# A change to a kernel

A Trainium2 kernel in raw Bass. Each change is traced through the code before it is run; then its result is given, and at the end why.

## The inputs

From the reference program:

~~~python
D_MODEL = 1024
BATCH = 1
SEQ = 256
DEPTH = 1
ATTN_HEAD_DIM = 64
ATTN_Q_HEADS = 16
ATTN_KV_HEADS = 2
ATTN_GROUP = ATTN_Q_HEADS // ATTN_KV_HEADS
ATTN_WIDTH = ATTN_Q_HEADS * ATTN_HEAD_DIM
ATTN_KV_WIDTH = ATTN_KV_HEADS * ATTN_HEAD_DIM
WINDOW = 128
ATTN_BLOCK = 128
HGRN_EXPAND = 128
HGRN_HEADS = D_MODEL // HGRN_EXPAND
HGRN_K = HGRN_EXPAND
HGRN_V = D_MODEL // HGRN_HEADS
HGRN_KEY_WIDTH = HGRN_HEADS * HGRN_K
HGRN_WIDTH = HGRN_HEADS * HGRN_V
CHUNK = 64
FFN_HIDDEN = -(-(8 * D_MODEL) // (3 * 256)) * 256
EPS = 1e-6
NEG_INF = -1e30
IN_SPLITS = (ATTN_WIDTH, ATTN_KV_WIDTH, ATTN_KV_WIDTH,
             HGRN_KEY_WIDTH, HGRN_KEY_WIDTH, HGRN_WIDTH, HGRN_WIDTH,
             D_MODEL, D_MODEL)
IN_WIDTH = sum(IN_SPLITS)
D_MIX = D_MODEL
SSD_WIDTH = D_MIX // 2
ATTN_WIDTH_2 = D_MIX - SSD_WIDTH
SSD_HEAD_DIM = 64
SSD_HEADS = SSD_WIDTH // SSD_HEAD_DIM
SSD_GROUPS = 2
SSD_HPG = SSD_HEADS // SSD_GROUPS
SSD_STATE = 128
SSD_CONV = 4
SSD_CHUNK = CHUNK
def setup_inputs(seed=0):
    out = dict(first_inputs(seed))
    for name, value in second_inputs(seed + 1).items():
        if name != "x":
            out[name + "_2"] = value
    return out
def setup_inputs(seed=0):
    import zlib
    import numpy as np
    out = dict(_drawn_inputs(seed))
    spreads = {}
    factors = {'b_in': 5.032,
     'attn_sinks': 8.0,
     'hgrn_lb_logits': 8.0,
     'hgrn_norm_g': 3.268,
     'norm_mix_w_2': 2.731,
     'ssd_conv_b_2': 8.0,
     'ssd_norm_w_2': 3.632,
     'norm_ffn_w_2': 3.052,
     'd_skip_2': 21.665}
    for name, (base, spread) in spreads.items():
        noise = np.random.default_rng([zlib.crc32(name.encode()), seed]).standard_normal(out[name].shape)
        drawn = base * np.exp(spread * noise) if base else spread * noise
        out[name] = __import__('jax').numpy.asarray(drawn.astype(out[name].dtype))
    for name, factor in factors.items():
        out[name] = (out[name] * factor).astype(out[name].dtype)
    return out
~~~

## The kernel

This version passes the check below. Parts that the changes do not touch are left out, as marked.

~~~python
from contextlib import ExitStack
import concourse.bass as bass
from concourse import mybir
F32 = mybir.dt.float32
F32R = mybir.dt.float32r
BF16 = mybir.dt.bfloat16
U32 = mybir.dt.uint32
ACT = mybir.ActivationFunctionType
ALU = mybir.AluOpType
AX_X = mybir.AxisListType.X
P = 128
D = 1024
KD = D // P
T = 256
TB = T // P
DH = 64
C = 64
FF = 2816
# ... lines 19 to 21 left out
NRAW, NHL = 4, 3
AHEAD = NHL - 1
KP = 4
W = 512
PAR = {}
NPAR = 0
for _name, _n in (("norm_mix_g", 8), ("b_in", 58), ("lb0", 8), ("lb1", 8), ("hgrn_norm_g", 8),
                  ("norm_ffn_g", 8), ("c", 8), ("norm_mix_w_2", 8), ("b_ada", 48),
                  ("conv_w", 32), ("conv_b", 8), ("d_skip", 4), ("ssd_norm_w", 4), ("norm_ffn_w_2", 8),
                  ("ffn_conv_w", 132), ("sinks", 16), ("dt_bias", 8), ("a_log", 8)):
    PAR[_name] = (NPAR, _n)
    NPAR += _n
def cm_tiles(bank=0):
    return [("cm", bank + m, m * P) for m in range(4)]
def tm_tiles(off, width, bank=2):
    return [("tm", bank + j, off, width, j) for j in range(TB)]
def group(weights, segments, tiles, evac, operand, kblocks=KD, kbase=0):
    head = kblocks % KP
    parts = [(0, head)] * (head > 0) + [(k, KP) for k in range(head, kblocks, KP)]
    return dict(w=weights, seg=segments, tiles=tiles, evac=evac, act=operand, parts=parts, kbase=kbase)
# ... lines 42 to 49 stand in the diff
    GROUPS[f"down{_i}"] = group("w_ffn_down", [(_i * W, W)], tm_tiles(0, W, 4 - 2 * _i), "DD", "Z", KF)
    GROUPS[f"oo{_i}"] = group("w_out_2", [(_i * W, W)], tm_tiles(0, W, 2 - 2 * _i), "DD", "PY")
    GROUPS[f"dd{_i}"] = group("w_down_2", [(_i * W, W)], tm_tiles(0, W, 4 - 2 * _i), "DD", "Z", KF)
GROUPS["kv"] = group("w_in", [(1024, 256)], [("cm", 0, 0)] + tm_tiles(128, 128), "ADD", "P1")
NF = FF // 256
for _i in range(NF):
    GROUPS[f"f{_i}"] = group(("w_ffn_gate", "w_ffn_up"), [(_i * 256, 256), (_i * 256, 256)], cm_tiles(), "AADD", "P1")
    GROUPS[f"u{_i}"] = group("w_up_2", [(_i * 256, 256), (FF + _i * 256, 256)], cm_tiles(_i % 2 * 4), "AAAA", "P1")
for _name, _c in (("z", 0), ("xs", 512), ("bc", 1024), ("q2", 1544), ("k2", 2056)):
    GROUPS[_name] = group("w_in_2", [(_c, W)], cm_tiles(), "AAAA", "P1")
GROUPS["v2"] = group("w_in_2", [(2568, W)], tm_tiles(0, W), "DD", "P1")
UNITS = [(1, 0, 0, 8, 1), (1, 0, 8, 8, 1), (1, 1, 0, 4, 2), (1, 1, 4, 4, 2), (1, 1, 8, 4, 2), (1, 1, 12, 4, 2),
# ... lines 62 to 69 stand in the diff
NSUM = 64
GATE_OF = {1: 0, 3: 1}
LATER = {("out1", 1): 1, ("down1", 5): 2, ("oo1", 1): 3}
NORM_OF = {"q0": 0, "f0": 1, "xs": 2, "u0": 3}
# ... lines 74 to 78 left out
def timeline():
# ... lines 80 to 83 left out
    def gemm(name, *after, only=None):
        parts = len(GROUPS[name]["parts"])
        for i in range(parts) if only is None else (only,):
            tl.append(("panel", name, i))
            tl.extend(later)
            later.clear()
            if (name, i) in WITH_ADA:
                tl.append(("ada", next(ada)))
            if i == parts - 1:
                tl.extend(before_evac.get(name, []))
                tl.append(("evac", name))
                if name.rstrip("0123456789") in ("f", "u", "xs", "bc", "hf"):
                    later.append(("tail", name))
            if i < len(after):
                tl.extend(after[i])
# ... lines 99 to 125 left out
    for i in range(NF):
        gemm(f"f{i}", [("ada_sum", f"f{i}")] * (f"f{i}" in SUM_AT), [])
    gemm("down0", [], [("ada_sum", "down0")])
# ... lines 129 to 139 stand in the diff
    for i in range(NF):
        gemm(f"u{i}")
    gemm("dd0")
# ... lines 143 to 145 left out
def build(nc, IN, out):
    TL = timeline()
    panels = [(e[1], e[2]) for e in TL if e[0] == "panel"]
    PIDX = {p: i for i, p in enumerate(panels)}
# ... lines 150 to 155 left out
    SIDX = {s: i for i, s in enumerate(stream)}
    slot_loads, landed = [0] * NRAW, []
    for i, (kind, q) in enumerate(stream):
        slot_loads[i % NRAW] += 16 * (i >= AHEAD) * (len(GROUPS[panels[q][0]]["seg"]) if kind == "w" else 1)
        landed.append(slot_loads[i % NRAW])
    with ExitStack() as ctx:
        on = Signals()
        on.a_exp = ctx.enter_context(nc.semaphore("a_exp"))
        on.abc_psum = ctx.enter_context(nc.semaphore("abc_psum"))
        on.ada_done = ctx.enter_context(nc.semaphore("ada_done"))
        on.ada_psum = ctx.enter_context(nc.semaphore("ada_psum"))
        on.adt = ctx.enter_context(nc.semaphore("adt"))
        on.bm_psum = ctx.enter_context(nc.semaphore("bm_psum"))
        on.cb = ctx.enter_context(nc.semaphore("cb"))
        on.cb_psum = ctx.enter_context(nc.semaphore("cb_psum"))
        on.consts = ctx.enter_context(nc.semaphore("consts"))
        on.conv0 = ctx.enter_context(nc.semaphore("conv0"))
        on.conv_done = ctx.enter_context(nc.semaphore("conv_done"))
        on.dsink = ctx.enter_context(nc.semaphore("dsink"))
        on.dt_abs = ctx.enter_context(nc.semaphore("dt_abs"))
        on.dt_e = ctx.enter_context(nc.semaphore("dt_e"))
        on.dt_ln = ctx.enter_context(nc.semaphore("dt_ln"))
        on.dt_psum = ctx.enter_context(nc.semaphore("dt_psum"))
        on.dtw_hi = ctx.enter_context(nc.semaphore("dtw_hi"))
        on.dtw_lo = ctx.enter_context(nc.semaphore("dtw_lo"))
        on.dve_step = ctx.enter_context(nc.semaphore("dve_step"))
        on.esink = ctx.enter_context(nc.semaphore("esink"))
        on.evac_act = ctx.enter_context(nc.semaphore("evac_act"))
        on.evac_dve = ctx.enter_context(nc.semaphore("evac_dve"))
        on.ext_done = ctx.enter_context(nc.semaphore("ext_done"))
        on.ext_out = ctx.enter_context(nc.semaphore("ext_out"))
        on.g_done = ctx.enter_context(nc.semaphore("g_done"))
        on.hE1 = ctx.enter_context(nc.semaphore("hE1"))
        on.hE2 = ctx.enter_context(nc.semaphore("hE2"))
        on.hE3 = ctx.enter_context(nc.semaphore("hE3"))
        on.hE4 = ctx.enter_context(nc.semaphore("hE4"))
        on.hE5 = ctx.enter_context(nc.semaphore("hE5"))
        on.hKk = ctx.enter_context(nc.semaphore("hKk"))
        on.hKp = ctx.enter_context(nc.semaphore("hKp"))
        on.hQp = ctx.enter_context(nc.semaphore("hQp"))
        on.hQq = ctx.enter_context(nc.semaphore("hQq"))
        on.hS = ctx.enter_context(nc.semaphore("hS"))
        on.h_final = ctx.enter_context(nc.semaphore("h_final"))
        on.hat = ctx.enter_context(nc.semaphore("hat"))
        on.hat_psum = ctx.enter_context(nc.semaphore("hat_psum"))
        on.hb_done = ctx.enter_context(nc.semaphore("hb_done"))
        on.hdl = ctx.enter_context(nc.semaphore("hdl"))
        on.hdm = ctx.enter_context(nc.semaphore("hdm"))
        on.hf_log = ctx.enter_context(nc.semaphore("hf_log"))
        on.hfin = ctx.enter_context(nc.semaphore("hfin"))
        on.hk_done = ctx.enter_context(nc.semaphore("hk_done"))
        on.hkt = ctx.enter_context(nc.semaphore("hkt"))
        on.hkt_psum = ctx.enter_context(nc.semaphore("hkt_psum"))
        on.hkv_psum = ctx.enter_context(nc.semaphore("hkv_psum"))
        on.hq_done = ctx.enter_context(nc.semaphore("hq_done"))
        on.hs_done = ctx.enter_context(nc.semaphore("hs_done"))
        on.hsh = ctx.enter_context(nc.semaphore("hsh"))
        on.in_R2 = ctx.enter_context(nc.semaphore("in_R2"))
        on.in_brow = ctx.enter_context(nc.semaphore("in_brow"))
        on.in_dtw = ctx.enter_context(nc.semaphore("in_dtw"))
        on.in_par = ctx.enter_context(nc.semaphore("in_par"))
        on.in_rel = ctx.enter_context(nc.semaphore("in_rel"))
        on.in_x = [ctx.enter_context(nc.semaphore(f"in_x{b}")) for b in range(4)]
        on.lb_diff = ctx.enter_context(nc.semaphore("lb_diff"))
        on.lb_sig = ctx.enter_context(nc.semaphore("lb_sig"))
        on.c_silu = ctx.enter_context(nc.semaphore("c_silu"))
        on.merged = ctx.enter_context(nc.semaphore("merged"))
        on.mh = ctx.enter_context(nc.semaphore("mh"))
        on.mixed = ctx.enter_context(nc.semaphore("mixed"))
        on.negmax = ctx.enter_context(nc.semaphore("negmax"))
        on.o_bcast = ctx.enter_context(nc.semaphore("o_bcast"))
        on.o_psum = ctx.enter_context(nc.semaphore("o_psum"))
        on.o_sq = ctx.enter_context(nc.semaphore("o_sq"))
        on.out_left = ctx.enter_context(nc.semaphore("out_left"))
        on.out_right = ctx.enter_context(nc.semaphore("out_right"))
        on.panel_done = ctx.enter_context(nc.semaphore("panel_done"))
        on.pool_step = ctx.enter_context(nc.semaphore("pool_step"))
        on.probs = ctx.enter_context(nc.semaphore("probs"))
        on.pt_done = ctx.enter_context(nc.semaphore("pt_done"))
        on.pt_psum = ctx.enter_context(nc.semaphore("pt_psum"))
        on.pv_psum = ctx.enter_context(nc.semaphore("pv_psum"))
        on.rt_done = ctx.enter_context(nc.semaphore("rt_done"))
        on.rd_done = ctx.enter_context(nc.semaphore("rd_done"))
        on.scores_done = ctx.enter_context(nc.semaphore("scores_done"))
        on.seg = ctx.enter_context(nc.semaphore("seg"))
        on.seg_exp = ctx.enter_context(nc.semaphore("seg_exp"))
        on.sig_part = ctx.enter_context(nc.semaphore("sig_part"))
# ... lines 243 to 247 left out
        on.sy = ctx.enter_context(nc.semaphore("sy"))
        on.sy_psum = ctx.enter_context(nc.semaphore("sy_psum"))
        on.tile_done = ctx.enter_context(nc.semaphore("tile_done"))
# ... lines 251 to 255 left out
        on.uh_done = ctx.enter_context(nc.semaphore("uh_done"))
        on.ur_zero = ctx.enter_context(nc.semaphore("ur_zero"))
        on.w_hi = ctx.enter_context(nc.semaphore("w_hi"))
        on.w_lo = ctx.enter_context(nc.semaphore("w_lo"))
# ... lines 260 to 268 left out
        on.gate_done = ctx.enter_context(nc.semaphore("gate_done"))
        on.in_bias = ctx.enter_context(nc.semaphore("in_bias"))
# ... lines 271 to 276 stand in the diff
        on.pre_done = ctx.enter_context(nc.semaphore("pre_done"))
        on.s2_done = ctx.enter_context(nc.semaphore("s2_done"))
# ... lines 279 to 281 left out
        on.aks = ctx.enter_context(nc.semaphore("aks"))
        on.pn = ctx.enter_context(nc.semaphore("pn"))
        on.o_gain = ctx.enter_context(nc.semaphore("o_gain"))
        on.o_ln = ctx.enter_context(nc.semaphore("o_ln"))
        on.o_r = ctx.enter_context(nc.semaphore("o_r"))
        on.yln = ctx.enter_context(nc.semaphore("yln"))
# ... lines 288 to 291 left out
        on.yT_done = ctx.enter_context(nc.semaphore("yT_done"))
        on.yTh = ctx.enter_context(nc.semaphore("yTh"))
        on.yrt = ctx.enter_context(nc.semaphore("yrt"))
# ... lines 295 to 297 left out
        on.yz = ctx.enter_context(nc.semaphore("yz"))
# ... lines 299 to 325 left out
        def sb(name, shape, dt=F32):
            return ctx.enter_context(nc.sbuf_tensor(name, shape, dt))
# ... lines 328 to 353 left out
        aQ, aK, aKS, aV = scr(0, KD, T), scr(8, T), scr(66, T), scr(9, TB, P)
# ... lines 355 to 358 left out
        hQ, hK, hB, T1, T2 = scr(38, 4, T), scr(42, 4, T), scr(46, 4, T), scr(50, 4, T), scr(54, 4, T)
        hV, hG = scr(58, TB, 512), scr(62, 4, T)
# ... lines 361 to 363 left out
        sY, sZ, sT = scr(34, 4, T), scr(38, 4, T), scr(42, 4, T)
        q2, k2, v2, R2 = scr(46, 4, T), scr(50, 4, T), scr(58, TB, 512), scr(62, 8, T)
# ... lines 366 to 375 left out
        CL, M0, M1, SL, OL, J = (sb(n, [P, P]) for n in ("CL", "M0", "M1", "SL", "OL", "J"))
        UT = sb("UT", [P, P], BF16)
        reset = sb("reset", [P, T], BF16)
        R0, R1, Ra, Rb = (sb(n, [P, TB]) for n in ("R0", "R1", "Ra", "Rb"))
        dtrow = scr(58, T)[0:8]
        XS, YS, S2, pre = sb("XS", [P, 2, TB]), sb("YS", [P, 2, TB]), sb("S2", [P, TB]), sb("pre", [P, TB])
        fetch, fetch2 = sb("fetch", [P, 1]), sb("fetch2", [P, 1])
        acc0, acc1 = sb("acc0", [P, W]), sb("acc1", [P, W])
        brow = sb("brow", [P, D])
        GATE = ((acc0[:], acc1[:]), (brow[:, 0:W], brow[:, W:D]))
        ACC = [acc0[:], acc1[:]] + [scr(28 + 2 * i, W) for i in range(8)] + [brow[:, 0:W], brow[:, W:D]]
        eps, negb = sb("eps", [P, 1]), sb("negb", [P, 8])
# ... lines 388 to 396 left out
        ps = ctx.enter_context(nc.psum_tensor("ps", [P, 8, 512], F32))
        ysum, rb = ps[:, 7, 0:T], ps[:, 7, T:2 * T]
# ... lines 399 to 403 left out
        pt67 = ps[:, 6:8, :].rearrange("p b n -> p (b n)")
        def pc(name, i=0, n=1):
# ... lines 406 to 412 stand in the diff
                return on.yT_done, NU1
# ... lines 414 to 420 stand in the diff
                return on.z_ready, NF + k // 2 + 1
            return on.u_ready, 8 * ("q0", "f0", "xs", "u0").index(name) + k + 1
# ... lines 423 to 496 left out
        def _(pool):
# ... lines 498 to 538 left out
            for e in TL:
                if e[0] == "hprep" and e[2] == 2:
                    pool.wait_ge(on.hE3, e[1] + 1)
                    pool.wait_ge(on.hQp, e[1] + 1)
                    pool.tensor_tensor(hQ, hQ, T2, ALU.mult).then_inc(on.hQq, 1)
                elif e[0] == "hprep" and e[2] == 3:
                    if e[1]:
                        pool.wait_ge(on.o_psum, 2 * e[1])
                    else:
                        pool.wait_ge(on.aks, 2)
                        pool.wait_ge(on.dtw_lo, 1)
                        pool.wait_ge(on.pv_psum, NU1)
                    pool.memset(hAT, 0.0).then_inc(on.hat_zero, 1)
        @block.scalar
        def _(act):
            def split_hi(q):
                i = SIDX["w", q]
                nk = GROUPS[panels[q][0]]["parts"][panels[q][1]][1]
                wd = sum(w for _, w in GROUPS[panels[q][0]]["seg"])
                act.wait_ge(on.raw[i % NRAW], landed[i])
                if q >= NHL:
                    act.wait_ge(*USED[q - NHL])
                nc.scalar.activation(wH[:, q % NHL, 0:nk, 0:wd], raw[:, i % NRAW, 0:nk, 0:wd], ACT.Copy).then_inc(on.w_hi, 1)
# ... lines 562 to 567 stand in the diff
                else:
                    act.wait_ge(on.in_x[2 * i + j], 16)
# ... lines 570 to 582 left out
            def root(n, j):
# ... lines 584 to 586 left out
                else:
                    act.wait_ge(on.sq_done, 4 * n + 3 + j)
                nc.scalar.activation(R0[:, j:j + 1], S2[:, j:j + 1] if n == 2 else XS[:, 1, j:j + 1], ACT.Sqrt,
                                     scale=1.0 / D, bias=pre[:, j:j + 1]).then_inc(on.rt_done, 1)
            def norm(n):
                nc.scalar.activation(fetch[:], eps[:], ACT.Sqrt)
                if n == 0:
                    for j in range(TB):
                        square(0, 0, j)
                for j in range(TB):
                    square(n, 1, j)
# ... lines 598 to 607 left out
                nc.scalar.activation(rbs, rb, ACT.Copy).then_inc(on.rb_copy, 1)
                if n in GATE_OF:
                    g = GATE_OF[n]
                    act.wait_ge(on.gate_psum, g + 1)
                    for i in range(2):
                        nc.scalar.activation(GATE[g][i], ps[:, 2 * g + i, :], ACT.Copy).then_inc(on.gate_done, 1)
                for k in range(KD):
                    if n == 0 and 0 < k < 4:
# ... lines 616 to 623 stand in the diff
                    else:
                        nc.scalar.activation(p1H[:, k], TMP[:, k], ACT.Identity,
                                             bias=shift(n, k)).then_inc(on.uh_done, 1)
                if n == 2:
                    act.wait_ge(on.sum_final, 1)
                    nc.scalar.activation(Ra[:], Ra[:], ACT.Sqrt, scale=1.0 / D, bias=eps[:, 0:1]).then_inc(on.rt_final, 1)
            def evac(name):
                g = name.rstrip("0123456789")
                i = int(name[len(g):] or 0)
                def each(dst, f, **kw):
                    for m, t in enumerate(GROUPS[name]["tiles"]):
                        if GROUPS[name]["evac"][m] == "A":
                            act.wait_ge(on.tile_done, TILE[name, m])
                            bias = {a: b(m) if callable(b) else b for a, b in kw.items()}
                            nc.scalar.activation(dst(m), ps[:, t[1], 0:T], f, **bias).then_inc(on.evac_act, 1)
# ... lines 639 to 644 stand in the diff
                    each(lambda m: G[:, 4 * i + m], ACT.Sigmoid, bias=lambda m: pc("b_in", b0 + 4 * i + m))
                elif g == "hq":
# ... lines 647 to 649 left out
                    for m in range(4):
                        act.wait_ge(on.tile_done, TILE[name, m])
                        nc.scalar.activation(SQ[i][:, m], ps[:, m, 0:T], ACT.Sigmoid,
                                             bias=pc("b_in", 10 + 4 * i + m)).then_inc(on.sig_part, 1)
                        nc.scalar.activation(hQ[:, m], ps[:, m, 0:T], ACT.Identity,
                                             bias=pc("b_in", 10 + 4 * i + m)).then_inc(on.evac_act, 1)
                elif g == "hf":
                    act.wait_ge(on.hq_done, i + 1)
                    if i:
# ... lines 659 to 667 stand in the diff
                        act.wait_ge(on.hfin, 2 * i)
                    each(lambda m: hG[:, m], ACT.Sigmoid, bias=lambda m: pc("b_in", 34 + 4 * i + m))
# ... lines 670 to 717 left out
            for e in TL:
# ... lines 719 to 739 left out
                elif k == "setup":
                    act.wait_ge(on.in_dtw, 16)
                    nc.scalar.activation(dtH[:], dtw, ACT.Copy).then_inc(on.dtw_hi, 1)
# ... lines 743 to 748 stand in the diff
                        act.wait_ge(on.pt_psum, u)
                    scale = 0.125 if kind == 1 else 1.0
# ... lines 751 to 753 left out
                    if kind == 1:
                        act.wait_ge(on.dsink, u + 1)
                        nc.scalar.activation(ES[:, u % 2, 0:nh], DS[:, u % 2, 0:nh], ACT.Exp).then_inc(on.esink, 1)
# ... lines 757 to 763 left out
                elif k == "pv":
                    u = e[1]
                    kind, n, h0, nh, nk = UNITS[u]
# ... lines 767 to 769 left out
                elif k == "hprep":
                    s = e[1]
                    if e[2] == 0:
                        act.wait_ge(on.hdm, s + 1)
                        nc.scalar.activation(T2, T1, ACT.Exp).then_inc(on.hE1, 1)
                    elif e[2] == 1:
                        act.wait_ge(on.hE1, s + 1)
                        nc.scalar.activation(T1, T1, ACT.Exp, scale=-1.0).then_inc(on.hE2, 1)
                    elif e[2] == 2:
                        act.wait_ge(on.hQp, s + 1)
                        nc.scalar.activation(T2, hB, ACT.Exp).then_inc(on.hE3, 1)
                        nc.scalar.activation(E5[:], hB[:, :, C - 1:T:C], ACT.Exp).then_inc(on.hE5, 1)
                    else:
                        act.wait_ge(on.hdl, s + 1)
                        nc.scalar.activation(T1, T1, ACT.Exp).then_inc(on.hE4, 1)
                        if s:
                            nc.scalar.activation(fetch[:], eps[:], ACT.Sigmoid)
                elif k == "hA":
                    s = e[1]
                    act.wait_ge(on.hkt_psum, s + 1)
                    for j in range(TB):
                        nc.scalar.activation(hKT[:, j], ps[:, 5 + j, :], ACT.Copy).then_inc(on.hkt, 1)
                elif k == "hC":
                    s = e[1]
                    for j in range(TB):
                        act.wait_ge(on.o_psum, 2 * s + j + 1)
                        v = ps[:, 4 + 3 * j, :].rearrange("p (h n) -> p h n", h=4)
                        nc.scalar.activation(T1[:, :, j * P:(j + 1) * P], v, ACT.Copy)
                        nc.scalar.activation(T2[:, :, j * P:(j + 1) * P], v, ACT.Square).then_inc(on.o_sq, 1)
                elif k == "hD":
                    s = e[1]
                    nc.scalar.activation(fetch[:], eps[:], ACT.Ln)
                    act.wait_ge(on.o_bcast, s + 1)
                    for i in range(2):
                        nc.scalar.activation(T2[:, 2 * i:2 * i + 2].rearrange("p h n -> p (h n)"), ps[:, 5 + i, :], ACT.Ln,
                                             scale=1.0 / P, bias=eps[:, 0:1]).then_inc(on.o_ln, 1)
                    for i in range(2):
# ... lines 807 to 812 stand in the diff
                    for i in range(2):
                        act.wait_ge(on.hfin, 2 * s + i + 1)
                        nc.scalar.activation(pyH[:, 4 * s + 2 * i:4 * s + 2 * i + 2], YF[s][:, 2 * i:2 * i + 2],
                                             ACT.Copy).then_inc(on.hsh, 1)
                elif k == "merge":
                    for kk in range(4 * e[1], 4 * e[1] + 4):
# ... lines 819 to 829 stand in the diff
                    for t in range(4):
                        act.wait_ge(on.yz, t + 1)
                        nc.scalar.activation(sT[:, t], sY[:, t], ACT.Square).then_inc(on.ysq, 1)
                elif k == "ysum":
                    nc.scalar.activation(fetch[:], eps[:], ACT.Ln)
                    act.wait_ge(on.yss, 1)
                    nc.scalar.activation(sT[:, 0], ysum, ACT.Ln, scale=1.0 / 512, bias=eps[:, 0:1]).then_inc(on.yln, 1)
                    act.wait_ge(on.yln, 1)
                    nc.scalar.activation(sT[:, 0], sT[:, 0], ACT.Exp, scale=-0.5).then_inc(on.yrt, 1)
                elif k == "snorm":
                    for t in range(4):
                        act.wait_ge(on.ytmp, t + 1)
                        nc.scalar.activation(pyH[:, t], sY[:, t], ACT.Copy).then_inc(on.snh, 1)
                elif k == "store":
                    for j in range(TB):
                        act.wait_ge(on.rd_done, 8 + j + 1)
                        act.wait_ge(on.hg_done, j + 1)
                        nc.scalar.activation(OUT[:, j, half(0)], HG[:, j, half(0)], ACT.Copy,
                                             scale=R1[:, j:j + 1]).then_inc(on.out_left, 1)
        @block.vector
        def _(dve):
# ... lines 851 to 856 left out
            def tt(o, a, b, op):
                return v.tensor_tensor(o, a, b, op)
            def stt(o, a, s, b, op0, op1):
                return v.scalar_tensor_tensor(out=o, in0=a, scalar=s, in1=b, op0=op0, op1=op1)
            def split_lo(q):
                i = SIDX["w", q]
                nk = GROUPS[panels[q][0]]["parts"][panels[q][1]][1]
                wd = sum(w for _, w in GROUPS[panels[q][0]]["seg"])
                dve.wait_ge(on.w_hi, q - AHEAD + 1)
                tt(wL[:, q % NHL, 0:nk, 0:wd], raw[:, i % NRAW, 0:nk, 0:wd],
                       wH[:, q % NHL, 0:nk, 0:wd].bitcast(F32), ALU.subtract).then_inc(on.w_lo, 1)
            def first_lo(q, k, n, last):
# ... lines 869 to 874 stand in the diff
                    step(stt(pre[:], XS[:, 0, :], EPS, YS[:, 0, :], ALU.mult, ALU.add))
                    v.tensor_scalar(pre[:], pre[:], 1.0 / D, EPS * EPS, ALU.mult, ALU.add).then_inc(on.pre_done, 1)
                else:
                    dve.wait_ge(on.sq_done, 4 * n + 2)
                    v.tensor_scalar(pre[:], XS[:, 0, :], 1.0 / D, EPS, ALU.mult, ALU.add).then_inc(on.pre_done, 1)
# ... lines 880 to 886 left out
            def read_ada(where):
                a, count = SUM_AT[where]
# ... lines 889 to 893 left out
            def norm(n):
# ... lines 895 to 907 left out
                def low(k):
                    dve.wait_ge(on.uh_done, 8 * n + k + 1)
                    if n < 2:
                        tt(p1L[:, k], TMP[:, k], p1H[:, k].bitcast(F32), ALU.subtract).then_inc(on.u_ready, 1)
                    else:
                        stt(p1L[:, k], TMP[:, k], shift(n, k), p1H[:, k].bitcast(F32), ALU.add,
                            ALU.subtract).then_inc(on.u_ready, 1)
# ... lines 915 to 918 left out
                for k in range(KD):
# ... lines 920 to 926 stand in the diff
                    elif n == 0 and k == 5:
# ... lines 928 to 936 stand in the diff
                    tt(Ra[:], XS[:, 0, :], XS[:, 1, :], ALU.add).then_inc(on.sum_final, 1)
            def evac(name):
                g = name.rstrip("0123456789")
                i = int(name[len(g):] or 0)
# ... lines 941 to 949 stand in the diff
                        tt(aV[:, j], ps[:, 2 + j, 0:P], vrow, ALU.add).then_inc(on.evac_dve, 1)
                elif g == "hq":
                    dve.wait_ge(on.evac_act, EV[name, 3][1])
                    tt(hQ, hQ, SQ[i], ALU.mult).then_inc(on.hq_done, 1)
                elif g == "hf":
                    dve.wait_ge(on.lb_sig, 2)
                    for h in range(4):
                        dve.wait_ge(on.evac_act, EV[name, h][1])
                        v.tensor_scalar(hK[:, h], T2[:, h], oml[:, 4 * i + h:4 * i + h + 1], None,
                                        ALU.mult).then_inc(on.hk_done, 1)
                elif g == "hi":
                    if i:
# ... lines 962 to 968 stand in the diff
                        tt(GA[:, 4 * i + m], ps[:, m, 0:T], GA[:, 4 * i + m], ALU.mult).then_inc(on.evac_dve, 1)
                elif g == "bh":
                    for m in range(4):
                        dve.wait_ge(on.tile_done, TILE[name, m])
                        tt(GB[:, 4 * i + m], ps[:, 4 * i + m, 0:T], GB[:, 4 * i + m], ALU.mult).then_inc(on.evac_dve, 1)
                        dve.wait_ge(on.evac_dve, EV[name, m][1])
                        tt(GA[:, 4 * i + m], GB[:, 4 * i + m], GA[:, 4 * i + m], ALU.add).then_inc(on.mixed, 1)
# ... lines 976 to 1046 left out
            for e in TL:
# ... lines 1048 to 1098 left out
                elif k == "scores":
                    u = e[1]
                    kind, n, h0, nh, nk = UNITS[u]
# ... lines 1102 to 1110 left out
                    v.tensor_scalar(NM[:, pu, 0:nh], RM[:, pu, 0:nh], -1.0, None, ALU.mult).then_inc(on.negmax, 1)
                    dve.wait_ge(on.negmax, u + 1)
# ... lines 1113 to 1121 stand in the diff
                        step(tt(SU[:, u % 2, 0:nh], SU[:, u % 2, 0:nh], ES[:, u % 2, 0:nh], ALU.add))
                    step(v.reciprocal(RD[:, u % 2, 0:nh], SU[:, u % 2, 0:nh]))
                    p = PR.rearrange("p (h b) n -> p h (b n)", h=nh)
                    tt(p, p, RD[:, u % 2, 0:nh].unsqueeze(2).broadcast_to([P, nh, nk * P]), ALU.mult).then_inc(on.pn, 1)
                elif k == "pv":
                    u = e[1]
                    kind, n, h0, nh, nk = UNITS[u]
# ... lines 1129 to 1265 left out
                    def low(t):
                        dve.wait_ge(on.snh, t + 1)
                        tt(pyL[:, t], sY[:, t], pyH[:, t].bitcast(F32), ALU.subtract).then_inc(on.snorm_done, 1)
# ... lines 1269 to 1279 left out
        def _(pe):
# ... lines 1281 to 1306 left out
            def ada_sum(where):
                a, count = SUM_AT[where]
# ... lines 1309 to 1315 left out
            def panel(name, part):
                q = PIDX[name, part]
                g = GROUPS[name]
                k0, nk = g["parts"][part]
# ... lines 1320 to 1326 stand in the diff
                        st = part == 0 and k == 0 and x == 0
                        en = final and k == nk - 1 and x == 2
# ... lines 1329 to 1331 left out
                        else:
                            last = mm(ps[:, t[1], 0:t[3]], at_[:, k0 + k, t[4] * P:(t[4] + 1) * P],
                                      wt[:, slot, k, t[2]:t[2] + t[3]], start=st, stop=en)
# ... lines 1335 to 1349 stand in the diff
                                pe.wait_ge(*operand_ready(name, KP + k))
# ... lines 1351 to 1364 stand in the diff
                else:
                    for m, t in enumerate(g["tiles"]):
# ... lines 1367 to 1374 stand in the diff
                if not final:
                    last.then_inc(on.panel_done, 1)
            pe.wait_ge(on.pool_step, 5)
            for e in TL:
# ... lines 1379 to 1408 left out
                elif k == "scores" and e[1] < 8 or k == "scores_mm":
                    u = e[1]
                    kind, n, h0, nh, nk = UNITS[u]
                    if u:
                        pe.wait_ge(on.probs, u)
                    if kind == 1:
                        pe.wait_ge(on.consts, 1)
                        pe.wait_ge(*EV["q1", 3])
                        pe.wait_ge(on.aks, 2)
                    else:
                        pe.wait_ge(*EV["q2", 3])
                        pe.wait_ge(*EV["k2", 3])
                        pe.wait_ge(on.in_R2, 16)
                        pe.wait_ge(on.seg, 2)
# ... lines 1423 to 1441 left out
                elif k == "pt":
                    u = e[1]
                    pe.wait_ge(on.pn, u + 1)
                    if u:
# ... lines 1446 to 1455 stand in the diff
                elif k == "pv":
                    u = e[1]
                    kind, n, h0, nh, nk = UNITS[u]
                    pe.wait_ge(on.pt_done, u + 1)
                    if kind == 1:
                        pe.wait_ge(*EV["kv", 2])
                    else:
                        pe.wait_ge(*EV["v2", 1])
# ... lines 1464 to 1472 left out
                elif k == "hA":
# ... lines 1474 to 1476 left out
                    if s == 0:
# ... lines 1478 to 1485 stand in the diff
                                t0 = j * P + c * C
                                last = mm(ps[C * c:C * c + C, 4, (4 * j + h) * C:(4 * j + h + 1) * C],
# ... lines 1488 to 1570 left out
                elif k == "sY":
                    g = e[1]
                    pe.wait_ge(on.g_done, g + 1)
                    if g:
                        pe.wait_ge(on.sy, 2 * g)
                    for hh in range(4):
                        h = 4 * g + hh
                        o = ps[C * (hh % 2):C * (hh % 2) + C, 7, (hh // 2) * T:(hh // 2 + 1) * T]
                        mm(o, XD[:, 0, h * DH:(h + 1) * DH], SG[:, hh, 0:T], start=True, stop=False)
# ... lines 1580 to 1586 stand in the diff
                    last.then_inc(on.yss, 1)
INPUTS = ["x", "w_in", "b_in", "w_branch_attn", "w_branch_hgrn", "w_out", "w_ffn_gate", "w_ffn_up", "w_ffn_down",
# ... lines 1589 to 1621 left out
~~~

## The check

Each version is built for the chip and then run in the instruction-level simulator with its race detector on. The run must end, and the outputs must be finite and agree with the reference within bounds. A version can fail by a data race, a semaphore race, a deadlock, NaN or inf, wrong values, a read of memory that it has not written, or a refusal by the build. The simulator fills memory that was never written with NaN and refuses most reads of bytes that still belong to an earlier tile.

## Change 1, to the kernel above

~~~diff
--- before.py
+++ after.py
@@ -42,8 +42,8 @@
 GROUPS = {}
 for _i in range(2):
     for _name, _c in (("q", 0), ("hq", 1280), ("hf", 2304), ("hg", 4352), ("ga", 5376), ("gb", 6400)):
-        GROUPS[f"{_name}{_i}"] = group("w_in", [(_c + _i * W, W)], cm_tiles(4 * _i if _name == "q" else 0), "AAAA", "P1")
-    GROUPS[f"hi{_i}"] = group("w_in", [(3328 + _i * W, W)], tm_tiles(0, W), "DD", "P1")
+        GROUPS[f"{_name}{_i}"] = group("w_in", [(_c + _i * W, W)], cm_tiles(4 * _i if _name in ("q", "hf", "hg") else 0), "AAAA", "P1")
+    GROUPS[f"hi{_i}"] = group("w_in", [(3328 + _i * W, W)], tm_tiles(0, W, 2 - 2 * _i), "DD", "P1")
     GROUPS[f"ba{_i}"] = group("w_branch_attn", [(_i * W, W)], cm_tiles(), "DDDD", "PY")
     GROUPS[f"bh{_i}"] = group("w_branch_hgrn", [(_i * W, W)], cm_tiles(4 * _i), "DDDD", "PY")
     GROUPS[f"out{_i}"] = group("w_out", [(_i * W, W)], tm_tiles(0, W, 2 * _i), "DD", "P1")
@@ -62,8 +62,8 @@
          (2, 0, 0, 8, 1), (2, 1, 0, 4, 2), (2, 1, 4, 4, 2)]
 NU1 = 6
 WITH_ADA = [(_n, 0) for _n in ("ga0", "hq0", "hq1", "hf1")]
-WITH_ADA += [(f"f{_i}", 0) for _i in range(1, NF)]
-WITH_ADA += [("down0", _i) for _i in range(1, 6)] + [("down1", _i) for _i in range(5)]
+WITH_ADA += [(f"f{_i}", 0) for _i in range(1, NF)] + [("f4", 1), ("f8", 1)]
+WITH_ADA += [("down0", _i) for _i in range(1, 6)] + [("down1", _i) for _i in range(3)]
 ADA_COL = (4, 5, 6, 7, 8, 9, 0, 1, 2, 3, 10, 11)
 SUM_AT = {"f3": (2, 1), "f5": (3, 1), "f7": (4, 1), "f9": (5, 1), "down0": (6, 1), "norm": (7, 3)}
 SUMS = list(SUM_AT)
@@ -129,11 +129,11 @@
     gemm("down1", [], [], [("squares", 2)], [], [], [("norm", 2)])
     gemm("xs", [("h_final",)], [("dt",)])
     gemm("bc", [("dt_turn",)])
-    gemm("q2", [], [("xdt",), ("sA", 0)])
-    gemm("k2", [("sY", 0), ("sA", 1)], [("sY", 1), ("scores", 6)])
-    gemm("v2", [("pt", 6)], [("scores", 7), ("pv", 6)])
-    gemm("z", [("pt", 7)], [("pv", 7), ("yz",), ("scores_mm", 8), ("ysum",), ("snorm",), ("scores", 8)])
-    gemm("oo0", [("pt", 8)], only=0)
+    gemm("z", [], [("xdt",), ("sA", 0)])
+    gemm("q2", [("sY", 0), ("sA", 1)], [("sY", 1), ("yz",)])
+    gemm("k2", [("ysum",)], [("snorm",), ("scores", 6)])
+    gemm("v2", [("pt", 6), ("scores", 7)], [("pv", 6), ("scores_mm", 8), ("pt", 7), ("scores", 8)])
+    gemm("oo0", [("pv", 7), ("pt", 8)], only=0)
     gemm("oo1", [("pv", 8)], only=0)
     gemm("oo0", only=1)
     gemm("oo1", [], [("norm", 3)], only=1)
@@ -271,6 +271,8 @@
         on.in_w0 = [ctx.enter_context(nc.semaphore(f"in_w0{k}")) for k in range(KP)]
         on.in_w1 = [ctx.enter_context(nc.semaphore(f"in_w1{k}")) for k in range(2)]
         on.first_hi = ctx.enter_context(nc.semaphore("first_hi"))
+        on.later_hi = ctx.enter_context(nc.semaphore("later_hi"))
+        on.later_lo = ctx.enter_context(nc.semaphore("later_lo"))
         on.first_lo = ctx.enter_context(nc.semaphore("first_lo"))
         on.in_gain = ctx.enter_context(nc.semaphore("in_gain"))
         on.mod_done = ctx.enter_context(nc.semaphore("mod_done"))
@@ -406,7 +408,7 @@
             return par[:, PAR[name][0] + i:PAR[name][0] + i + n]
         FIRST_USE = ("q0", "ba0", "bh0", "out0", "f0", "down0", "xs", "oo0", "u0", "dd0")
         OPND = {"P1": (p1H, p1L), "PY": (pyH, pyL), "Z": (zH, zL)}
-        def operand_ready(name, k):
+        def operand_ready(name, k, j=1):
             if name[:3] == "out":
                 return on.merged, k + 1
             if name[:2] == "ba":
@@ -414,7 +416,7 @@
             if name[:2] == "bh":
                 return on.hs_done, k // 2 + 1
             if name[:2] == "oo":
-                return (on.snorm_done, k + 1) if k < 4 else (on.yT_done, 9)
+                return (on.snorm_done, k + 1) if k < 4 else (on.yT_done, 8 + k // 6 if j else 7)
             if name[:4] == "down":
                 return on.z_ready, k // 2 + 1
             if name[:2] == "dd":
@@ -562,6 +564,14 @@
             def first_hi(q, k, n):
                 act.wait_ge((on.in_w1 if q else on.in_w0)[k // n], 16)
                 nc.scalar.activation(wH[:, q, k:k + n, :], raw[:, q, k:k + n, :], ACT.Copy).then_inc(on.first_hi, 1)
+            def later_hi(n, k):
+                q = AHEAD + next(PIDX[p] for p in LATER if LATER[p] == n)
+                i = SIDX["w", q]
+                if k == 0:
+                    act.wait_ge(on.raw[i % NRAW], landed[i])
+                    act.wait_ge(*USED[q - NHL])
+                nc.scalar.activation(wH[:, q % NHL, k:k + 1, :], raw[:, i % NRAW, k:k + 1, :],
+                                     ACT.Copy).then_inc(on.later_hi if k < KP - 1 else on.w_hi, 1)
             def square(n, i, j):
                 if n:
                     act.wait_ge(*EV[f"{RES[n]}{i}", j])
@@ -616,8 +626,8 @@
                         first_hi(0, k, 1)
                     elif n == 0 and k in (4, 5):
                         first_hi(1, 2 * k - 8, 2)
-                    elif n and k == 4:
-                        split_hi(AHEAD + next(PIDX[p] for p in LATER if LATER[p] == n))
+                    elif n and k < KP:
+                        later_hi(n, k)
                     act.wait_ge(on.tmp_done, 8 * n + k + 1)
                     if n < 2:
                         nc.scalar.activation(p1H[:, k], TMP[:, k], ACT.Copy).then_inc(on.uh_done, 1)
@@ -639,6 +649,10 @@
                 if g == "q" and name in ("q0", "q1"):
                     each(lambda m: aQ[:, 4 * i + m], ACT.Identity, bias=lambda m: pc("b_in", 4 * i + m))
                 elif name == "kv":
+                    act.wait_ge(on.tile_done, TILE[name, 0])
+                    for b in range(2):
+                        nc.scalar.activation(aKS[C * b:C * b + C], ps[C - C * b:P - C * b, 0, 0:T], ACT.Identity,
+                                             bias=pc("b_in", 8)[C - C * b:P - C * b]).then_inc(on.aks, 1)
                     each(lambda m: aK, ACT.Identity, bias=lambda m: pc("b_in", 8))
                 elif g in ("ga", "gb"):
                     b0, G = (42, GA) if g == "ga" else (50, GB)
@@ -659,9 +673,9 @@
                         act.wait_ge(on.hfin, 2 * i)
                     for m in range(4):
                         act.wait_ge(on.tile_done, TILE[name, m])
-                        nc.scalar.activation(T1[:, m], ps[:, m, 0:T], ACT.Sigmoid,
+                        nc.scalar.activation(T1[:, m], ps[:, 4 * i + m, 0:T], ACT.Sigmoid,
                                              bias=pc("b_in", 18 + 4 * i + m)).then_inc(on.sig_part, 1)
-                        nc.scalar.activation(T2[:, m], ps[:, m, 0:T], ACT.Sigmoid, scale=-1.0,
+                        nc.scalar.activation(T2[:, m], ps[:, 4 * i + m, 0:T], ACT.Sigmoid, scale=-1.0,
                                              bias=negb[:, 4 * i + m:4 * i + m + 1]).then_inc(on.evac_act, 1)
                 elif g == "hg":
                     if i:
@@ -743,6 +757,7 @@
                 elif k == "scores":
                     u = e[1]
                     kind, n, h0, nh, nk = UNITS[u]
+                    nc.scalar.activation(fetch[:], eps[:], ACT.Exp)
                     act.wait_ge(on.negmax, u + 1)
                     act.wait_ge(on.scores_done, u + 1)
                     if u:
@@ -807,6 +822,8 @@
                         act.wait_ge(on.o_ln, 2 * s + i + 1)
                         nc.scalar.activation(T2[:, 2 * i:2 * i + 2], T2[:, 2 * i:2 * i + 2], ACT.Exp,
                                              scale=-0.5).then_inc(on.o_r, 1)
+                    if s == 0:
+                        nc.scalar.activation(fetch[:], eps[:], ACT.Sigmoid)
                 elif k == "hsplit":
                     s = e[1]
                     act.wait_ge(*USED[PIDX["ba1", 1]])
@@ -819,11 +836,13 @@
                         act.wait_ge(on.mixed, kk + 1)
                         nc.scalar.activation(p1H[:, kk], GA[:, kk], ACT.Copy).then_inc(on.mh, 1)
                 elif k == "dt_turn":
+                    nc.scalar.activation(fetch[:], eps[:], ACT.Exp)
                     act.wait_ge(on.dt_abs, 1)
                     nc.scalar.activation(DE[:], DA[:], ACT.Exp).then_inc(on.dt_e, 1)
                     act.wait_ge(on.dt_e, 1)
                     nc.scalar.activation(DE[:], DE[:], ACT.Ln, bias=1.0).then_inc(on.dt_ln, 1)
                 elif k == "sA":
+                    nc.scalar.activation(fetch[:], eps[:], ACT.Exp)
                     act.wait_ge(on.seg, e[1] + 1)
                     nc.scalar.activation(SG, SG, ACT.Exp).then_inc(on.seg_exp, 1)
                 elif k == "yz":
@@ -869,6 +888,12 @@
                 dve.wait_ge(on.first_hi, k + 1 if q == 0 else KP + k // n + 1)
                 tt(wL[:, q, k:k + n, :], raw[:, q, k:k + n, :], wH[:, q, k:k + n, :].bitcast(F32),
                    ALU.subtract).then_inc(on.w_lo if last else on.first_lo, 1)
+            def later_lo(n, k):
+                q = AHEAD + next(PIDX[p] for p in LATER if LATER[p] == n)
+                i = SIDX["w", q]
+                dve.wait_ge(*((on.later_hi, 3 * n - 1) if k == 0 else (on.w_hi, q - AHEAD + 1)))
+                tt(wL[:, q % NHL, k:k + 2, :], raw[:, i % NRAW, k:k + 2, :], wH[:, q % NHL, k:k + 2, :].bitcast(F32),
+                   ALU.subtract).then_inc(on.w_lo if k else on.later_lo, 1)
             def before(n):
                 if n == 2:
                     dve.wait_ge(on.ysq_done, 2)
@@ -920,7 +945,7 @@
                     if k in (4, 6, 7):
                         dve.wait_ge(on.ut_psum, 3 * n + {4: 1, 6: 2, 7: 3}[k])
                     stt(TMP[:, k], un(k), gain(n, k), rbs, ALU.mult, ALU.mult).then_inc(on.tmp_done, 1)
-                    if k and (n == 0 or k != 4):
+                    if k:
                         low(k - 1)
                     if n == 0 and 0 < k < 4:
                         first_lo(0, k, 1, k == 3)
@@ -928,9 +953,8 @@
                         first_lo(1, 0, 2, False)
                     elif n == 0 and k == 6:
                         first_lo(1, 2, 2, True)
-                    elif n and k == 3:
-                        low(3)
-                        split_lo(AHEAD + next(PIDX[p] for p in LATER if LATER[p] == n))
+                    elif n and k in (5, 7):
+                        later_lo(n, k // 2 * 2 - 4)
                 low(KD - 1)
                 if n == 2:
                     dve.wait_ge(on.sq_done, 12)
@@ -941,9 +965,6 @@
                 if name in ("q0", "q1", "q2"):
                     return
                 if name == "kv":
-                    dve.wait_ge(on.evac_act, EV[name, 0][1])
-                    for b in range(2):
-                        v.tensor_copy(aKS[C * b:C * b + C], aK[C - C * b:P - C * b]).then_inc(on.aks, 1)
                     dve.wait_ge(on.in_brow, 32)
                     for j in range(TB):
                         dve.wait_ge(on.tile_done, TILE[name, 1 + j])
@@ -962,7 +983,7 @@
                         dve.wait_ge(on.o_psum, 2 * i)
                     for j in range(TB):
                         dve.wait_ge(on.tile_done, TILE[name, j])
-                        tt(hV[:, j], ps[:, 2 + j, :], brow[:, i * W:(i + 1) * W], ALU.add).then_inc(on.evac_dve, 1)
+                        tt(hV[:, j], ps[:, GROUPS[name]["tiles"][j][1], :], brow[:, i * W:(i + 1) * W], ALU.add).then_inc(on.evac_dve, 1)
                 elif g == "ba":
                     for m in range(4):
                         dve.wait_ge(on.tile_done, TILE[name, m])
@@ -1113,9 +1134,6 @@
                     if kind == 1:
                         tt(two(DS), two(NM), sinks, ALU.add).then_inc(on.dsink, 1)
                         dve.wait_ge(on.dsink, u + 1)
-                elif k == "pt":
-                    u = e[1]
-                    kind, n, h0, nh, nk = UNITS[u]
                     dve.wait_ge(on.probs, u + 1)
                     if kind == 1:
                         dve.wait_ge(on.esink, u + 1)
@@ -1320,7 +1338,7 @@
                 aH, aL = OPND[g["act"]]
                 slot = q % NHL
                 final = part == len(g["parts"]) - 1
-                if q > 1:
+                if q > 1 and not (part == 1 and name in NORM_OF):
                     pe.wait_ge(on.w_lo, SIDX["w", q] + 1)
                 def product(t, k):
                     for x, (wt, at_) in enumerate(((wH, aH), (wH, aL), (wL, aH))):
@@ -1335,15 +1353,18 @@
                     return last
                 if (name, part) in (("f0", 0), ("u0", 0)):
                     pe.wait_ge(on.gate_done, 2 if name == "f0" else 4)
+                if (name, part) == ("hf1", 0):
+                    pe.wait_ge(on.o_ln, 2)
                 if (name, part) == ("bh1", 0):
                     pe.wait_ge(on.o_ln, 4)
-                if (name, part) == ("q0", 1):
-                    pe.wait_ge(on.first_lo, KP)
+                if part == 1 and name in NORM_OF:
+                    n = NORM_OF[name]
+                    pe.wait_ge(*((on.later_lo, n) if n else (on.first_lo, KP)))
                     for k in range(2):
                         pe.wait_ge(*operand_ready(name, KP + k))
                         for t in g["tiles"]:
                             last = product(t, k)
-                    pe.wait_ge(on.w_lo, 2)
+                    pe.wait_ge(on.w_lo, SIDX["w", q] + 1)
                     for t in g["tiles"]:
                         for k in range(2, 4):
                             if t is g["tiles"][0]:
@@ -1351,14 +1372,13 @@
                             last = product(t, k)
                         last.then_inc(on.tile_done, 1)
                 elif part == 0 and name in FIRST_USE:
-                    for m, t in enumerate(g["tiles"]):
-                        if (name, m) in BANKFREE:
-                            pe.wait_ge(*BANKFREE[name, m])
                     for k in range(nk):
                         pe.wait_ge(*operand_ready(name, k))
                         if q == 0:
                             pe.wait_ge(*((on.first_lo, k + 1) if k < 3 else (on.w_lo, 1)))
-                        for t in g["tiles"]:
+                        for m, t in enumerate(g["tiles"]):
+                            if k == 0 and (name, m) in BANKFREE:
+                                pe.wait_ge(*BANKFREE[name, m])
                             last = product(t, k)
                     if name in NORM_OF:
                         last_turn(NORM_OF[name])
@@ -1367,8 +1387,8 @@
                         if part == 0 and (name, m) in BANKFREE:
                             pe.wait_ge(*BANKFREE[name, m])
                         for k in range(nk):
-                            if m == 0 and name in FIRST_USE:
-                                pe.wait_ge(*operand_ready(name, k0 + k))
+                            if m == 0 and name in FIRST_USE or name == "oo0":
+                                pe.wait_ge(*operand_ready(name, k0 + k, m))
                             last = product(t, k)
                         if final:
                             last.then_inc(on.tile_done, 1)
@@ -1446,10 +1466,8 @@
                         pe.wait_ge(on.yT_done, u)
                         pe.wait_ge(on.pt_done, u)
                     if u == NU1:
-                        pe.wait_ge(on.sy, 4)
+                        pe.wait_ge(on.yln, 1)
                         pe.wait_ge(on.cb, 2)
-                    if u == len(UNITS) - 1:
-                        pe.wait_ge(on.yrt, 1)
                     for b in range(8):
                         last = tr(pt67[:, b * P:(b + 1) * P], PR[:, b, :])
                     last.then_inc(on.pt_psum, 1)
@@ -1478,8 +1496,7 @@
                         pe.wait_ge(on.yT_done, NU1)
                         pe.wait_ge(on.probs, NU1)
                     else:
-                        pe.wait_ge(on.o_sq, 2 * s)
-                        pe.wait_ge(on.o_ln, 2 * s)
+                        pe.wait_ge(*EV["hg1", 3])
                     for j in range(TB):
                         for h in range(4):
                             for c in range(2):
@@ -1580,7 +1597,7 @@
                         last = mm(o[:, P:T], XD[:, 1, h * DH:(h + 1) * DH], SG[:, hh, T:T + P], start=False, stop=True)
                     last.then_inc(on.sy_psum, 1)
                 elif k == "ysum":
-                    pe.wait_ge(on.pt_done, 8)
+                    pe.wait_ge(on.sy, 4)
                     for t in range(4):
                         pe.wait_ge(on.ysq, t + 1)
                         last = mm(ysum, ones[:], sT[:, t], start=t == 0, stop=t == 3)
~~~

### Trace

1. Hunks in order.
 - GROUPS: hf1 and hg1 move to banks 4-7, hi1 to banks 0-1.
 - WITH_ADA: two pieces move from `down1` to f4 and f8.
 - Timeline: z goes first, then q2, k2, v2; yz, ysum and snorm come earlier; scores, pt and pv are regrouped.
 - New semaphores `later_hi` and `later_lo`; `operand_ready` gains `j`.
 - ACT: `later_hi`; two aKS writes from PSUM bank 0; hf reads bank `4 * i + m`; extra `fetch` activations.
 - DVE: `later_lo`; the order of `low`; aKS copies removed; the hi bank comes from the tile list; the pt work merges into scores.
 - PE: part 1 of f0, xs and u0 takes the split path; BANKFREE is waited per tile; the waits of oo0, hf1, pt 6, hA and ysum change.

2. Ada pieces. Before: 4 + 10 + 5 + 5 = 24. After: 4 + 10 + 2 + 5 + 3 = 24. f4 and f8 each have parts (0,4) and (4,4), so part 1 exists and `next(ada)` is still called 24 times. By f3, pieces 0 to 5 have been issued as before, and later pieces only come earlier. The f9 sum (5,1) needs 12 pieces if two make a column, and 13 or more are out by then. The order holds.

3. Later weight split, ACT side. LATER ("out1", 1) plus AHEAD = 2 names f0 part 1. ("down1", 5) names xs part 1, since 22 k-blocks give parts 0 to 5. ("oo1", 1) names u0 part 1. For n = 1, k = 0, 1, 2 raise `later_hi` to 3 and k = 3 raises `w_hi`. The waits on raw and on USED[q-3] stand at k = 0. USED[q-3] is the panel one before the LATER panel, already issued. One `w_hi` increment per panel remains.

4. Later weight split, DVE side. At k = 5, `5 // 2 * 2 - 4` is 0, and the wait is `later_hi >= 3 * n - 1`: 2, 5 and 8. Each means k = 0 and 1 of that turn. At k = 7 the index is 2, the wait is `w_hi` at q - 1, and the increment is `w_lo`. So `later_lo` becomes n and `w_lo` still rises once. Could `low(3)` be lost? The condition is now plain `if k`, so k = 4 calls `low(3)`, and each of 0 to 7 is called once.

5. PE on these panels. Part 1 skips the early `w_lo` wait, takes `later_lo >= n`, multiplies k = 0 and 1, then waits for `w_lo` at SIDX + 1 before k = 2 and 3. Only wH and wL blocks 0 and 1 are read before that, and `later_lo` covers both. For q0, q = 1 and SIDX + 1 = 2, the old constant. Is there a cycle through `ut_psum`? DVE needs its third value at k = 7, and PE reaches `last_turn` after part 0, before part 1. No cycle.

6. BANKFREE in the FIRST_USE path now stands inside the tile loop at k == 0, before that tile's first product. Every tile is guarded before its `start=True` matmul.

7. aKS. For b = 0 ACT reads `ps[64:128, 0, 0:T]` with the bias of partitions 64-127 and writes aKS[0:64]. For b = 1 it reads 0-63 and writes 64-127. Input and bias share partitions; the starts are 0 and 64. ACT may read PSUM. `tile_done` of kv tile 0 is waited first, and two increments give `aks` = 2, as PE and Pool wait. The bank is freed by evac_act of the later aK activation on the same ACT queue, which the Trainium skill (PSUM page) calls strict FIFO.

8. HGRN banks. hi0 uses banks 2-3 and hi1 banks 0-1, and DVE reads the bank named in the tile list. hf1 writes banks 4-7. ACT reads `4 * i + m` in both activations. hC 0 read banks 4 and 7, hD 0 banks 5 and 6. PE waits `o_ln >= 2` before hf1 part 0. That follows o_bcast and both Ln reads, and ACT issued the o_sq reads earlier. hg1 uses the same four banks after hf1; the `each` form reads t[1].

9. Does the new wait deadlock? It needs hD 0 ahead of hf1 part 0 in the timeline, and hA 1 needs hg1 ahead of it. The deciding lines 99 to 125 are left out. The old ACT code already held the hf or hg evacuation for `hfin` of the first half, which follows hD 0, so the placement is plausible. For hA 1, `EV["hg1", 3]` implies hf1's `o_ln` wait, so the removed o_sq and o_ln waits are covered.

10. Scores merged with pt on DVE. DVE at scores u raises negmax to u + 1, then waits for `probs` u + 1. ACT waits for negmax and `pt_psum` u. PE pt u - 1 precedes scores u in the printed part: pt 6 then scores 7; pt 7 then scores 8; pt 8 follows scores 8. PE scores_mm 8 waits `probs >= 8`, from scores 7, already emitted. PE pt 7 waits pn 8, also from scores 7, and yT_done 7, from pv 6 just before. pt 8 waits yT_done 8, from pv 7. No cycle appears, and PR is not overwritten before its transpose.

11. SSD part. ysum writes bank 7 after `sy >= 4`, the last sY evacuations. ACT's Ln reads it and raises `yln`. pt 6 writes banks 6-7 after `yln >= 1` and `cb >= 2`. ysum no longer needs `pt_done` 8, because no second-layer pt precedes it; k2's ysum comes before v2's pt 6. scores 6 follows the evacuation of q2 and k2. yz now follows z's evacuation and sY 1.

12. sZ = scr(38, 4) is now filled before sA 0. Whether XD, SG or conv buffers overlap it stands in lines 361 to 363, left out.

13. oo0 part 1. m = 0 is token block 0, written by unit 6, so yT_done 7 suffices. m = 1, k = 4, 5 gives 8 (unit 7, heads 0-3); k = 6, 7 gives 9 (unit 8). oo1 part 1 follows on the same queue, and its operands are complete by then. The units' ranges match exactly.

14. The extra `fetch` activations write one private tile on ACT and carry no increment. Two semaphores are added.

15. No printed line produces a fault. The riskiest new accesses are hf1's writes to banks 4-7, closed by `pe.wait_ge(on.o_ln, 2)`, and the early sZ write, whose overlap is not printed. The forecast is a pass, with doubt kept for the unprinted timeline and scratch map.

Verdict before the run: it passes the check (chance of passing: 70 in 100).

### Result

The version failed with a data race.

~~~text
RaceCondition: Single-core race (core 0)
READ(arena) without proper synchronization with prior op WRITE(arena) which is Activation instruction #44, but this READ is only synchronized with Activation instructions through #43.
Prior Instruction I-614 : ACT Activation wait:S[tile_done]>=9 out=[dt.float32@arena_set+6144:[[22016, 128], [1, 256]]] in=[dt.float32@ps_set:[[4096, 128], [1, 256]], dt.float32@par_set+16:[[382, 128], [1, 1]], 1, 0] func=ActivationFunctionType.Identity  update:S[evac_act]++1
Current Instruction I-3851 :  PE Matmult out=[dt.float32@ps_set+2048:[[4096, 128], [1, 128]]] in=[dt.float32@arena_set+6144:[[22016, 64], [1, 128]], dt.float32@arena_set+4096:[[22016, 64], [1, 128]]] start_tensor_calc=False stop_tensor_calc=True tile_size=(64, 128) tile_position=(0, 0) 
  F
~~~

## Trying a fix

The message's prior instruction, I-614, waits for `tile_done` 9, takes its bias at par+16 (`b_in` starts at 8, plus 8) and raises `evac_act`: it is the aK activation of "kv". I-3851, a PE matmul, reads the same arena+6144; its other operand starts 2048 lower, which is `scr(8, T)` against `scr(0, ...)`, so aK against aQ. Formerly DVE waited for aK's evacuation before copying aKS, so `aks >= 2` also covered aK. Change 1 raises `aks` from two ACT activations that stand before the aK one: they are covered through #43, aK is #44. PE's `EV["q1", 3]` is earlier still. Step 7 followed the bank, not this read. PE needs `EV["kv", 0]`. Swapping the activations instead could free bank 0 before aKS reads it. Pool's `aks` wait is followed by `pv_psum`, behind these scores.

~~~diff
--- before.py
+++ after.py
@@ -1436,4 +1436,5 @@
                         pe.wait_ge(*EV["q1", 3])
                         pe.wait_ge(on.aks, 2)
+                        pe.wait_ge(*EV["kv", 0])
                     else:
                         pe.wait_ge(*EV["q2", 3])
~~~

The new wait counts the increment of the aK activation itself, so every first-layer score matmul follows that write. No cycle arises: the activation waits only for `tile_done` of kv tile 0, which the preceding aKS activations already needed. No semaphore or memory is added. The remaining risk is a second fault behind this one, in the moved HGRN banks, the early sZ write or the merged scores work, whose neighbours are partly left out. Chance of passing: 77 in 100.

The patched version failed with a data race.

~~~text
RaceCondition: Single-core race (core 0)
WRITE(fetch) without proper synchronization with prior op WRITE(fetch) which is Activation instruction #396, but this WRITE is only synchronized with Activation instructions through #391.
Prior Instruction I-1347 : ACT Activation out=[dt.float32@fetch_set:[[1, 128], [1, 1]]] in=[dt.float32@eps_set:[[1, 128], [1, 1]], 0, 1, 0] func=ActivationFunctionType.Exp 
Current Instruction I-1353 : ACT Activation out=[dt.float32@fetch_set:[[1, 128], [1, 1]]] in=[dt.float32@eps_set:[[1, 128], [1, 1]], 0, 1, 0] func=ActivationFunctionType.Exp 
~~~

### A second try, on top of the first

The first fault is gone; a second one that it hid shows. The message names two ACT writes of `fetch`, both Exp, with nothing waited between them: the later is synchronized only through #391, the earlier is #396. Change 1 put such writes in scores, dt_turn and sA; step 14 called them harmless, but ACT order alone does not order two writes. The pair is likely sA 0 and sA 1: after sA 0's `fetch` the sA branch of ACT waits only for `seg`, which does not follow it. dt_turn waits for its own `dt_e`, ysum for `yln`, hD for `o_ln`. In scores u the `fetch` stands before that branch's own `pt_psum` wait; ACT's pt lines, which may hold an earlier wait, are left out. With both writes kept on the same bytes, a repair needs a wait or an explicit drain covering the previous write: here `seg_exp` for sA, and `probs` before scores as a precaution.

~~~diff
--- before.py
+++ after.py
@@ -758,4 +758,6 @@
                     u = e[1]
                     kind, n, h0, nh, nk = UNITS[u]
+                    if u:
+                        act.wait_ge(on.probs, u)
                     nc.scalar.activation(fetch[:], eps[:], ACT.Exp)
                     act.wait_ge(on.negmax, u + 1)
@@ -843,4 +845,6 @@
                     nc.scalar.activation(DE[:], DE[:], ACT.Ln, bias=1.0).then_inc(on.dt_ln, 1)
                 elif k == "sA":
+                    if e[1]:
+                        act.wait_ge(on.seg_exp, e[1])
                     nc.scalar.activation(fetch[:], eps[:], ACT.Exp)
                     act.wait_ge(on.seg, e[1] + 1)
~~~

sA 1 now waits for the Exp that follows sA 0's `fetch` write, and scores u for the probabilities of unit u - 1. Neither can block: `seg_exp` was raised earlier on ACT, and `probs` at u is already implied by the `pt_psum` wait a few lines below. No tile or semaphore is added. Left open are norm 3's `fetch` after scores 8, likely covered by ACT's pv wait, and races further on in the unprinted scratch map. Chance of passing: 70 in 100.

The patched version passed the check.

The run confirms both patches together; the patched version was not run on a chip. `EV["kv", 0]` cures the first race. The two `fetch` hunks were not tested apart: the sA pair is an inference, and where `probs` is raised is left out. Step 14 did not call the writes harmless; it said "one private tile on ACT and carry no increment". The second message does not say that nothing was waited between the two writes, only that no wait covered the first; ACT's lines 719 to 739 are left out. No printed line reads `fetch`, so the second patch orders what the check reports and changes no value in the printed code.

## Why change 1 failed

By the code and the messages, a semaphore value covers only the instruction that raised it and what is ordered before that instruction. Before the change, `dve.wait_ge(on.evac_act, EV[name, 0][1])` ahead of the copies made `aks` carry `aK` as well.

The second message gives the other rule: in this check two ACT writes of the same bytes need, before the second, a wait or an explicit drain that covers the first, even where no printed line reads the tile.

On a chip the order is missing too. The Trainium skill's PSUM page ties an engine-attached increment to its own instruction's completion, so PE may read stale `aK`. The kv matmuls of tiles 1 and 2, queued on PE after tile 0, may often hide it; not run.

The trace in hindsight. Step 7 missed the first fault. It counted "two increments give `aks` = 2, as PE and Pool wait" and checked the `aKS` bytes and the release of bank 0. The removed DVE wait was never listed with what it carried, and `aK` was not followed to its reader. `EV["kv", 2]` stands only in `pv`, after the scores. ACT's in-order queue, which step 7 cited, helps the later bank release; it says nothing to a PE waiting on an earlier ACT instruction.

Step 14 noted that the `fetch` activations share one tile and carry no increment, but did not ask what orders one write after the last. The patched version adds waits for that before scores and sA.

Step 15 inherited both omissions in "No printed line produces a fault". Step 9's "plausible" was no closure either, though neither message concerns it. The counts in steps 2 and 13 recount correctly.

To carry over. When a wait is removed or a semaphore comes to be raised by another instruction, as when a copy moves to another engine, check every reader that waited on that semaphore: the old wait may have been what ordered another buffer too, and an increment from an instruction issued before that buffer's write does not order it. Check a shared scratch tile in the same way: in this check each new ACT write of the same bytes needs a wait or an explicit drain that covers the last one, even when ACT made both.
